# A change to a kernel

A Trainium2 kernel in raw Bass. Each change is traced through the code before it is run; then its result is given, and at the end why.

## The inputs

From the reference program:

~~~python
D_MODEL = 1024
BATCH = 1
SEQ = 512
DEPTH = 1
HEAD_DIM = 64
N_MOBA_HEADS = 6
N_FOX_HEADS = 6
CONV_CH = 256
MOBA_W = N_MOBA_HEADS * HEAD_DIM
FOX_W = N_FOX_HEADS * HEAD_DIM
MIX_W = MOBA_W + FOX_W + CONV_CH
SPLIT_SIZES = [MOBA_W, MOBA_W, MOBA_W, FOX_W, FOX_W, FOX_W, N_FOX_HEADS, CONV_CH, CONV_CH, CONV_CH]
IN_W = int(sum(SPLIT_SIZES))
SPLIT_IDX = [int(v) for v in np.cumsum(SPLIT_SIZES)[:-1]]
MOBA_BLOCK = 256
MOBA_TOPK = 3
MOBA_Q_CHUNK = 32
FOX_Q_BLOCK = 128
CONV_WIDTH = 3
REL_BUCKETS = 32
REL_MAX_DIST = 128
D_FF = -(-8 * D_MODEL // (3 * 256)) * 256
RMS_EPS = 1e-6
kernel_name = "hybrid_moba_fox_shortconv_block"
_drawn_inputs = setup_inputs
def setup_inputs(seed: int = 0) -> dict:
    key = jax.random.key(seed)
    ks = jax.random.split(key, 14)
    f32 = jnp.float32
    nrm = lambda k, shape, s: (jax.random.normal(k, shape, f32) * s).astype(f32)
    return {
        "x": nrm(ks[0], (BATCH, SEQ, D_MODEL), 1.0),
        "w_in": nrm(ks[1], (DEPTH, D_MODEL, IN_W), D_MODEL ** -0.5),
        "b_f": 2.0 + nrm(ks[2], (DEPTH, N_FOX_HEADS), 0.1),
        "conv_w": nrm(ks[3], (DEPTH, CONV_WIDTH, CONV_CH), CONV_WIDTH ** -0.5),
        "w_out": nrm(ks[4], (DEPTH, MIX_W, D_MODEL), MIX_W ** -0.5),
        "rel_bias": nrm(ks[5], (REL_BUCKETS, N_MOBA_HEADS), 0.5),
        "g_pre_mix": 1.0 + nrm(ks[6], (DEPTH, D_MODEL), 0.05),
        "g_post_mix": 1.0 + nrm(ks[7], (DEPTH, D_MODEL), 0.05),
        "g_pre_ffn": 1.0 + nrm(ks[8], (DEPTH, D_MODEL), 0.05),
        "g_post_ffn": 1.0 + nrm(ks[9], (DEPTH, D_MODEL), 0.05),
        "w_gate": nrm(ks[10], (DEPTH, D_MODEL, D_FF), D_MODEL ** -0.5),
        "w_up": nrm(ks[11], (DEPTH, D_MODEL, D_FF), D_MODEL ** -0.5),
        "w_down": nrm(ks[12], (DEPTH, D_FF, D_MODEL), D_FF ** -0.5),
    }
def setup_inputs(seed=0):
    import zlib
    import numpy as np
    out = dict(_drawn_inputs(seed))
    spreads = {}
    factors = {'b_f': 18.787}
    for name, (base, spread) in spreads.items():
        noise = np.random.default_rng([zlib.crc32(name.encode()), seed]).standard_normal(out[name].shape)
        drawn = base * np.exp(spread * noise) if base else spread * noise
        out[name] = __import__('jax').numpy.asarray(drawn.astype(out[name].dtype))
    for name, factor in factors.items():
        out[name] = (out[name] * factor).astype(out[name].dtype)
    return out
~~~

## The kernel

This version passes the check below. Parts that the changes do not touch are left out, as marked.

~~~python
from contextlib import ExitStack
import concourse.bass as bass
from concourse import mybir
ALU = mybir.AluOpType
ACT = mybir.ActivationFunctionType
F32 = mybir.dt.float32
F32R = mybir.dt.float32r
BF16 = mybir.dt.bfloat16
P = 128
SEQ = 512
D = 1024
TT = SEQ // P
KT = D // P
DH = 64
N_MOBA = 6
N_FOX = 6
PAIRS = (N_MOBA + N_FOX) // 2
MOBA_PAIRS = N_MOBA // 2
CONV_CH = 256
D_FF = 2816
FT = D_FF // P
# ... lines 22 to 24 left out
SCALE = DH ** -0.5
MASKED = -1.0e30
BUCKETS = 32
REL = 640
LO_COL = 32
U_WOUT = 24
U_GU = U_WOUT + KT
# ... lines 32 to 39 stand in the diff
HALF = SEQ // 2
HK = KT // 2
# ... lines 42 to 47 left out
PROJ = (0, 1)
SBANK = (2, 3)
TBANK = (4, 5)
OBANK = 6
VTBANK = 7
# ... lines 53 to 59 stand in the diff
F_GROUP = 3
CONV_GROUP = group(PAIRS, 0)
GROUPS = CONV_GROUP + 6
WOUT_SLOT = ("ext0", 0, 1, 2, 3, "ext1", "ext2", "ext3")
def unit_group(u):
    return group(u // 3, u % 3)
def slot_groups(u):
    if u < U_WOUT:
        return unit_group(u - 4) + 1
    slot = WOUT_SLOT[u - U_WOUT]
# ... lines 70 to 88 left out
def hybrid_block(nc, x, w_in_units, w_f, b_f, conv_w, w_out, rel_bias, bucket_onehot, g_pre_mix, g_post_mix,
                 g_pre_ffn, g_post_ffn, w_gate_units, w_up_units, w_down, out):
    rel_rows = nc.dram_tensor("rel_rows", (N_MOBA, REL), F32, kind="Internal")
    cum_rows = nc.dram_tensor("cum_rows", (N_FOX, SEQ), F32, kind="Internal")
    x1_rows = nc.dram_tensor("x1_rows", (SEQ, D), F32, kind="Internal")
    with ExitStack() as ctx:
        def sem(name):
            return ctx.enter_context(nc.semaphore(name))
        base = (nc.sbuf_base + 63) // 64 * 64
        KB = 1024
        def at(name, offset, shape, dt=F32):
            return nc.alloc_sbuf_tensor_at(name, shape, dt, offset=base + offset)
        o = 0
        x_sb = at("x_sb", o, [P, TT, D])
        h2_f = [at(f"h2_f{t}", o + 4 * KB * t, [P, KT, P]) for t in range(TT)]; o += 16 * KB
        hn_hi = at("hn_hi", o, [P, KT, SEQ], F32R)
# ... lines 105 to 118 stand in the diff
        o += 32 * KB
        raw = [at(f"raw{n}", o + 4 * KB * n, [P, KT, P]) for n in range(RAW)]; o += 4 * KB * RAW
        w_hi = [at(f"w_hi{n}", o + 8 * KB * n, [P, KT, P], F32R) for n in range(4)]
        w_lo = [at(f"w_lo{n}", o + 8 * KB * n + 4 * KB, [P, KT, P], F32R) for n in range(4)]; o += 32 * KB
# ... lines 123 to 141 left out
        bias = at("bias", a + 62 * KB, [P, 2, 2, SEQ])
# ... lines 143 to 147 left out
        mix_y = at("mix_y", a + 16 * KB, [P, 2, D])
        g_post_mix_b = at("g_post_mix_b", a + 56 * KB, [P, D])
# ... lines 150 to 168 stand in the diff
        ident = at("ident", o, [P, P]); o += 512
        ident_b = at("ident_b", o, [P, P], BF16); o += 256
# ... lines 171 to 174 left out
        wf_hl = at("wf_hl", o, [P, KT, LO_COL + N_FOX], F32R); o += 1216
        eps = at("eps", o, [P, 1]); o += 32
# ... lines 177 to 184 stand in the diff
        row_sum = at("row_sum", o, [P, STEPS]); o += 192
        row_inv = at("row_inv", o, [P, STEPS]); o += 192
# ... lines 187 to 194 left out
        bank = ctx.enter_context(nc.psum_tensor("bank", [P, 8, SEQ], F32))
# ... lines 196 to 206 left out
        out_done = sem("out_done")
# ... lines 208 to 211 left out
        sq_done = sem("sq_done")
        std_done = sem("std_done")
# ... lines 214 to 218 left out
        hi_done = sem("hi_done")
        lo_done = sem("lo_done")
# ... lines 221 to 251 left out
        mix_normed = sem("mix_normed")
# ... lines 253 to 256 left out
        h2_lo = sem("h2_lo")
        gate_done = sem("gate_done")
# ... lines 259 to 268 stand in the diff
        y_done = sem("y_done")
        x1_out = [sem(f"x1_out{t}") for t in range(TT)]
        x1_back = sem("x1_back")
# ... lines 272 to 278 left out
        form_lo_done = sem("form_lo_done")
        prod = sem("prod")
        s1_done = sem("s1_done")
        post = sem("post")
# ... lines 283 to 290 stand in the diff
            return raw[u][:, :, :].rearrange("p (h k) n -> p h k n", h=2)
        def split_slot(u):
            if U_WOUT <= u < U_GU:
                slot = WOUT_SLOT[u - U_WOUT]
                if isinstance(slot, int):
                    return w_hi[slot], w_lo[slot]
# ... lines 297 to 304 stand in the diff
        def _(sp):
            def load(u, src, free_value=None):
                if free_value is not None:
                    sp.wait_ge(lo_done, free_value)
                sp.dma_start(raw[u % RAW][:, :, :], src).then_inc(raw_in[u % RAW], 16)
            def unit(w, n):
                return w[n].rearrange("p (k n) -> p k n", n=P)
            def rows(w, k):
                return w[P * k:P * (k + 1), :].rearrange("p (k n) -> p k n", n=P)
            for t in range(TT):
                sp.dma_start(x_sb[:, t, :], x[P * t:P * (t + 1), :]).then_inc(x_in[t], 16)
            load(0, unit(w_in_units, 0))
            sp.dma_start(g_mix_c[:, :], g_pre_mix).then_inc(small_in, 16)
            sp.dma_start(bf_c[:, :], b_f).then_inc(small_in, 16)
# ... lines 319 to 321 left out
            sp.dma_start(relb[0:BUCKETS, :], rel_bias).then_inc(tables_in, 16)
            sp.dma_start(onehot[:, :], bucket_onehot).then_inc(tables_in, 16)
            sp.dma_start(wf_raw[:, :, :], w_f).then_inc(wf_in, 16)
            for u in range(3, U_WOUT):
                load(u, unit(w_in_units, u), u - RAW + 1 if u >= RAW else None)
            for n, k in enumerate(WOUT_ORDER):
                load(U_WOUT + n, rows(w_out, k), U_WOUT + n - RAW + 1)
            for j in range(2 * PLAIN + 4):
                load(U_GU + j, unit((w_gate_units, w_up_units)[j % 2], j // 2), U_GU + j - RAW + 1)
            with sp.Fori(1, SP_PAIRS // 2) as i:
                for par in range(2):
                    sp.wait_ge(form_lo_done, i * 8 + 4 * (par - 1))
# ... lines 334 to 356 stand in the diff
            nc.gpsimd.memset(ident[:, :], 1.0).then_inc(consts_done, 1)
            nc.gpsimd.memset(ident_b[:, :], 1.0).then_inc(consts_done, 1)
# ... lines 359 to 373 left out
            def load_bias(p):
# ... lines 375 to 381 left out
                for h in range(2):
                    if p < MOBA_PAIRS:
                        src = bass.AP(rel_rows, (2 * p + h) * REL, [[1, P], [1, SEQ]])
                    else:
                        src = bass.AP(cum_rows, (2 * (p - MOBA_PAIRS) + h) * SEQ, [[0, P], [1, SEQ]])
# ... lines 387 to 405 left out
            def token_sums(c):
                first, second = h2_f[c], h2_f[c + 2]
# ... lines 408 to 418 left out
            def weight_sums(par, read):
# ... lines 420 to 422 left out
                a11 = gate[:, 0:HK, :]
                a21, a22 = up[:, 0:HK, :], up[:, HK:KT, :]
                nc.gpsimd.tensor_tensor(sum_f[:, 0, :, :], a21, a22, ALU.add).then_inc(form_sum, 1)
                nc.gpsimd.tensor_tensor(sum_f[:, 2, :, :], a11, a21, ALU.subtract).then_inc(form_sum, 1)
# ... lines 427 to 433 left out
            pool.wait_ge(form_lo_done, H3B + 1)
            weight_sums(1, raw_count(1))
            with pool.Fori(1, SP_PAIRS // 2) as i:
                for par in range(2):
                    pool.wait_ge(form_lo_done, i * 8 + (4 * par - 4 + H3B + 1))
# ... lines 439 to 447 stand in the diff
                hi, _ = split_slot(u)
                v = u if value is None else value
                act_e.wait_ge(raw_in[u % RAW], 16 * (v // RAW + 1) if value is None else value)
                nc.scalar.copy(hi[:, :, :], raw[u % RAW][:, :, :]).then_inc(hi_done, 1)
            def sum_squares(n, t, src, junk):
                nc.scalar.activation(junk, src, ACT.Square, accum_out=sumsq[:, n, t:t + 1]).then_inc(sq_done, 1)
                act_e.wait_ge(sq_done, norm_no(n, t))
                nc.scalar.activation(std[:, n, t:t + 1], sumsq[:, n, t:t + 1], ACT.Sqrt, bias=eps[:, :],
                                     scale=1.0 / D).then_inc(std_done, 1)
            nc.scalar.preload_act_table(ACT.Sqrt)
# ... lines 458 to 463 left out
            for k in range(KT):
                act_e.wait_ge(xT_done, k + 1)
                nc.scalar.activation(hn_hi[:, k, :], bank[:, XT_BANKS[k], :], ACT.Copy,
                                     scale=g_mix_c[:, k:k + 1]).then_inc(hn_hi_done, 1)
# ... lines 468 to 474 left out
            def evac_hi(G):
# ... lines 476 to 483 left out
                dst = (q_hl, k_hl)[j][p % 2]
                for h in range(2):
                    last = nc.scalar.activation(dst[0:DH, h, :], bank[DH * h:DH * (h + 1), PROJ[G % 2], :], ACT.Copy,
                                                scale=SCALE if j == 0 else 1.0)
# ... lines 488 to 565 left out
            def evac_h2(t):
                for b in range(2):
                    act_e.wait_ge(h2T_done, 2 * t + b + 1)
                    src = bank[:, TBANK[b], :].rearrange("p (k q) -> p k q", q=P)
# ... lines 570 to 572 left out
                    nc.scalar.copy(h2_f[t][:, 4 * b:4 * b + 4, :], src).then_inc(h2_f_done, 1)
            for t in range(TT):
                if t == TT - 1:
                    for n in range(2):
                        act_e.wait_ge(mix_unit_used, 4 + n)
                        split(U_GU + 2 + n)
# ... lines 579 to 582 left out
                sum_squares(SQ2, t, bank[:, b:b + 2, :].rearrange("p a n -> p (a n)"), mix_sq[:, :])
                act_e.wait_ge(x1_done, t + 1)
                sum_squares(SQ3, t, x_sb[:, t, :], mix_sq[:, :])
            evac_h2(TT - 1)
# ... lines 587 to 595 stand in the diff
                act_e.wait_ge(raw_in[2 * par], read)
                nc.scalar.copy(form_hi[par][:, A11:A12 + 1, :, :], halves_of(2 * par)).then_inc(form_hi_done, 1)
            def sum_hi(par, first, count):
                if first == S3:
                    act_e.wait_ge(form_sum, count)
                act_e.wait_ge(form_rest_sum, count - (first == S1))
                nc.scalar.copy(form_hi[par][:, first:first + 2, :, :], sum_f[:, first - S1:first - S1 + 2, :, :]
                               ).then_inc(form_hi_done, 1)
            def up_hi(par, read):
                act_e.wait_ge(raw_in[2 * par + 1], read)
                nc.scalar.copy(form_hi[par][:, A22, :, :], raw[2 * par + 1][:, HK:KT, :]).then_inc(form_hi_done, 1)
            def silu_second(q, par):
                act_e.wait_ge(post, q * 5 + (C12 + 1))
# ... lines 609 to 629 left out
            for n in (T2, T3, T1, T4):
                nc.scalar.copy(tok_hi[:, n, :, :], tok_f[:, n, :, :]).then_inc(tok_hi_done, 1)
            for f in range(PLAIN):
                silu(f, f)
            def turn(q, par):
                more = not isinstance(q, int) or q < LAST_Q
                if more:
                    if isinstance(q, int) and q == 0:
                        act_e.wait_ge(h2_lo, 2 * TT)
                        act_e.wait_ge(up_done, PLAIN)
# ... lines 640 to 656 stand in the diff
            with act_e.Fori(1, SP_PAIRS // 2 - 1) as i:
                for par in range(2):
                    turn(i * 2 + par, par)
# ... lines 660 to 710 stand in the diff
                dve.wait_ge(std_done, norm_no(n, t))
                nc.vector.reciprocal(rstd[:, n, t:t + 1], std[:, n, t:t + 1]).then_inc(rstd_done, 1)
                dve.wait_ge(rstd_done, norm_no(n, t))
            nc.vector.memset(relb[BUCKETS:BUCKETS + 1, :], MASKED).then_inc(after_set, 1)
            for t in range(TT):
                inverse_std(SQ1, t)
                nc.vector.tensor_scalar(xn[:, t, :], x_sb[:, t, :], rstd[:, SQ1, t:t + 1], None,
                                        ALU.mult).then_inc(xn_done, 1)
# ... lines 719 to 732 left out
            def conv_tail(G):
                c, m = divmod(G - CONV_GROUP, 3)
                src = bank[:, PROJ[G % 2], :]
# ... lines 736 to 924 left out
            def form_rest(q, par, part):
# ... lines 926 to 930 left out
                else:
                    first = S1 if part == H3A else S3
                    src, sl = sum_f[:, first - S1:first - S1 + 2, :, :], slice(first, first + 2)
# ... lines 934 to 952 left out
            def product_of(q, par):
                dve.wait_ge(post, q * 5 + (C21 + 1))
                dve.wait_ge(silu_done, q * 2 + (PLAIN + 2))
                dst = act[:, q + PLAIN, :] if isinstance(q, int) else \
                    act[:, bass.ds(q + PLAIN, 1), :].rearrange("p o n -> p (o n)")
                nc.vector.tensor_tensor(dst, up_sb[:, par, :], silu_g[:, par, :], ALU.mult).then_inc(act_done, 1)
            def sum_v6(q, par):
                dve.wait_ge(s1_done, q + 1)
                dve.wait_ge(prod, q * 7 + (P6 + 1))
                nc.vector.tensor_tensor(sp_v6[:, :], bank[:, SBANKS[par][1], 0:HALF], sp_s1[:, :], ALU.add
                                        ).then_inc(post, 1)
            def sum_v67(q, par):
                dve.wait_ge(prod, q * 7 + (P7 + 1))
                dve.wait_ge(post, q * 5 + (V6 + 1))
                nc.vector.tensor_tensor(sp_v67[:, :], bank[:, SBANKS[par][2], 0:HALF], sp_v6[:, :], ALU.add
                                        ).then_inc(post, 1)
            def up_second(q, par):
                dve.wait_ge(prod, q * 7 + (P5 + 1))
                dve.wait_ge(post, q * 5 + (V67 + 1))
                nc.vector.tensor_tensor(up_sb[:, par, HALF:SEQ], bank[:, SBANKS[par][3], 0:HALF], sp_v67[:, :],
                                        ALU.add).then_inc(post, 1)
            def up_first(q, par):
# ... lines 975 to 986 stand in the diff
            for part in (H3A, H3B, H2):
                form_rest(0, 0, part)
            for m, n in enumerate((T2, T3, T1, T4)):
                dve.wait_ge(tok_hi_done, m + 1)
                nc.vector.tensor_tensor(tok_lo[:, n, :, :], tok_f[:, n, :, :], tok_hi[:, n, :, :], ALU.subtract
                                        ).then_inc(tok_lo_done, 1)
            for f in range(PLAIN):
                gated(f)
            def turn(q, par):
                more = not isinstance(q, int) or q < LAST_Q
                before = not isinstance(q, int) or q >= 1
                if before:
                    gate_second(q - 1, 1 - par)
                if more:
# ... lines 1001 to 1021 stand in the diff
                up_first(q, par)
            for q in range(2):
                turn(q, q)
            with dve.Fori(1, SP_PAIRS // 2 - 1) as i:
                for par in range(2):
                    turn(i * 2 + par, par)
            for q in (LAST_Q - 1, LAST_Q):
# ... lines 1029 to 1070 stand in the diff
                (sh, sl), (mh, ml) = st, mv
                nc.tensor.matmul(out_ap, sh, mh, start=first, stop=False)
                nc.tensor.matmul(out_ap, sh, ml, start=False, stop=False)
                return nc.tensor.matmul(out_ap, sl, mh, start=False, stop=last)
            pe.wait_ge(consts_done, 5)
            for t in range(TT):
                pe.wait_ge(xn_done, t + 1)
                for k in range(6):
                    mm = nc.tensor.transpose(bank[:, XT_BANKS[k], P * t:P * (t + 1)],
                                             xn[:, t, P * k:P * (k + 1)], ident[:, :])
                    if t == TT - 1:
                        mm.then_inc(xT_done, 1)
            def proj_step(G, u, k):
# ... lines 1084 to 1087 left out
                hi, lo = w_hi[u % 4], w_lo[u % 4]
                mm = product(bank[:, PROJ[G % 2], :], (hi[:, k, :], lo[:, k, :]), (hn_hi[:, k, :], hn_lo[:, k, :]),
# ... lines 1090 to 1098 left out
            def pass_of(j, ks, weight, part, first=False, last=False):
                for k in ks:
                    mm = nc.tensor.matmul(bank[:, PROJ[j], :], weight[j][:, k, :], part[:, k, :],
# ... lines 1102 to 1105 left out
            for k in early:
# ... lines 1107 to 1111 left out
                if 1 <= k <= 2:
                    for t in range(TT):
                        mm = nc.tensor.transpose(bank[:, XT_BANKS[5 + k], P * t:P * (t + 1)],
# ... lines 1115 to 1279 left out
            def block_product(bank_no, par, form, mv, first):
                for k in range(HK):
                    st = form_hi[par][:, form, k, :], form_lo[par][:, form, k, :]
                    (sh, sl), (mh, ml) = st, mv(k)
                    out_ap = bank[:, bank_no, 0:HALF]
                    nc.tensor.matmul(out_ap, sh, mh, start=first and k == 0, stop=False, skip_group_check=True)
                    nc.tensor.matmul(out_ap, sh, ml, start=False, stop=False, skip_group_check=True)
                    mm = nc.tensor.matmul(out_ap, sl, mh, start=False, stop=k == HK - 1, skip_group_check=True)
# ... lines 1288 to 1292 left out
            def pair(q, par):
# ... lines 1294 to 1314 left out
                block_product(a_bank, par, A12, direct(HK, 0), False)
                pe.wait_ge(form_lo_done, q * 4 + (H2 + 1))
                if first_pair:
                    pe.wait_ge(tok_lo_done, 4)
                pe.wait_ge(post, q * 5 + (V67 + 1))
                block_product(d_bank, par, A22, tokens(T4), False)
                pe.wait_ge(post, q * 5 + (C22 + 1))
                block_product(c_bank, par, S4, direct(HK, HALF), False)
            for q in range(2):
                pair(q, q)
# ... lines 1325 to 1365 stand in the diff
    dist = np.maximum(np.arange(REL) - (P - 1), 0)
    exact = BUCKETS // 2
    far = np.log(np.maximum(dist, 1).astype(np.float32) / np.float32(exact)) / np.float32(math.log(128 / exact))
    large = np.minimum(exact + (far * np.float32(BUCKETS - exact)).astype(np.int32), BUCKETS - 1)
    bucket = np.where(dist < exact, dist, large)
    bucket = np.where(np.arange(REL) < P - 1, BUCKETS, bucket)
    return (np.arange(BUCKETS + 1)[:, None] == bucket[None, :]).astype(np.float32)
def kernel(x, w_in, b_f, conv_w, w_out, rel_bias, g_pre_mix, g_post_mix, g_pre_ffn, g_post_ffn, w_gate, w_up,
           w_down):
# ... lines 1375 to 1377 left out
    def units(w):
# ... lines 1379 to 1407 left out
    for name, a in arrays.items():
        a = np.ascontiguousarray(a)
        ins[f"in_{name}"] = a
        args.append(nc.dram_tensor(f"in_{name}", a.shape, mybir.dt.from_np(a.dtype), kind="ExternalInput").ap())
# ... lines 1412 to 1415 left out
~~~

## The check

Each version is built for the chip and then run in the instruction-level simulator with its race detector on. The run must end, and the outputs must be finite and agree with the reference within bounds. A version can fail by a data race, a semaphore race, a deadlock, NaN or inf, wrong values, a read of memory that it has not written, or a refusal by the build. The simulator fills memory that was never written with NaN and refuses most reads of bytes that still belong to an earlier tile.

## Change 1, to the kernel above

~~~diff
--- before.py
+++ after.py
@@ -32,8 +32,18 @@
 U_DOWN = U_GU + 2 * FT
 WOUT_ORDER = [6, 0, 1, 2, 3, 4, 7, 5]
 RAW = 4
-LOOP_DOWN = 16
-LAST = FT - LOOP_DOWN
+DK = FT // 2
+DOWN_PRODUCTS = 7
+DOWN_GROUPS = ((3, 5), (5, 7), (7, 9), (9, 11), (0, 2), (2, 3))
+DG = len(DOWN_GROUPS)
+DOWN_SPLITS = DOWN_PRODUCTS * DG
+DSLOTS = 4
+A_BANK, B_BANK, C_BANK = 0, 2, 4
+DOWN_CHAIN = ((A_BANK, True), (C_BANK, True), (A_BANK, False), (C_BANK, False), (A_BANK, False), (B_BANK, True),
+              (A_BANK, False))
+DOWN_SOURCE = (("x", "in", 1), ("x", "added", 1), ("x", "added", 2), ("y", "in", 1), ("y", "added", 1), ("y", "in", 2),
+               ("x", "added", 3))
+TAIL_GROUP = 2
 PLAIN = 2
 SP_PAIRS = FT - PLAIN
 LAST_Q = SP_PAIRS - 1
@@ -53,7 +63,6 @@
 XT_BANKS = (2, 3, 4, 5, 6, 7, 2, 3)
 MIX_BANKS = (2, 0, 2, 0)
 GU_BANKS = ((6, 7), (2, 3))
-DOWN_BANKS = (0, 4, 6, 2)
 STEPS = 8 * PAIRS
 def group(p, j):
     return j if p == 0 else 4 + 3 * (p - 1) + j
@@ -105,14 +114,9 @@
         hn_lo = at("hn_lo", o + 16 * KB, [P, KT, SEQ], F32R)
         sp_s1, sp_v6, sp_v67, sp_g2 = (at(name, o + (2 * k + 1) * KB, [P, HALF])
                                        for k, name in enumerate(("sp_s1", "sp_v6", "sp_v67", "sp_g2")))
-        last3 = o
-        lact_hi = at("lact_hi", o + 8 * KB, [P, LAST, SEQ], F32R)
-        lact_lo = at("lact_lo", o + 20 * KB, [P, LAST, SEQ], F32R); o += 32 * KB
+        o += 32 * KB
         cat_hi = at("cat_hi", o, [P, KT, SEQ], F32R)
         cat_lo = at("cat_lo", o + 16 * KB, [P, KT, SEQ], F32R)
-        last_at = [o, o + 8 * KB, o + 16 * KB, last3]
-        last_hi = [at(f"last_hi{n}", last_at[n], [P, KT, P], F32R) for n in range(4)]
-        last_lo = [at(f"last_lo{n}", last_at[n] + 4 * KB, [P, KT, P], F32R) for n in range(4)]
         tok_hi = at("tok_hi", o, [P, 4, HK, HALF], F32R)
         tok_f = at("tok_f", o + 16 * KB, [P, 4, HK, HALF])
         tok_lo = at("tok_lo", o + 16 * KB, [P, 4, HK, HALF], F32R)
@@ -150,19 +154,27 @@
         g_pre_ffn_b = at("g_pre_ffn_b", a + 60 * KB, [P, D])
         mix_sq = at("mix_sq", a + 64 * KB, [P, D])
         act = at("act", a, [P, FT, SEQ])
-        silu_g = at("silu_g", a + 58 * KB, [P, 2, SEQ])
-        for n, where in enumerate((a + 48 * KB, 72 * KB)):
-            last_hi.append(at(f"last_hi{4 + n}", where, [P, KT, P], F32R))
-            last_lo.append(at(f"last_lo{4 + n}", where + 4 * KB, [P, KT, P], F32R))
+        silu_g = at("silu_g", a + 59 * KB, [P, 2, SEQ])
         form_hi = [at("form_hi0", 96 * KB, [P, 7, HK, P], F32R), at("form_hi1", 0, [P, 7, HK, P], F32R)]
         form_lo = [at("form_lo0", a + 44 * KB, [P, 7, HK, P], F32R), at("form_lo1", 112 * KB, [P, 7, HK, P], F32R)]
-        sum_f = at("sum_f", a + 62 * KB, [P, 4, HK, P])
-        act_hi = at("act_hi", a + 62 * KB, [P, 2, SEQ], F32R)
-        act_lo = at("act_lo", a + 66 * KB, [P, 2, SEQ], F32R)
-        g_post_ffn_b = at("g_post_ffn_b", a + 56 * KB, [P, D])
-        ff_y = at("ff_y", a, [P, TT, D])
-        ff_sq = at("ff_sq", a + 16 * KB, [P, D])
-        o = a + 70 * KB
+        sum_f = at("sum_f", a + 63 * KB, [P, 4, HK, P])
+        down_x = at("down_x", 74 * KB, [P, DK, SEQ])
+        down_y = at("down_y", 48 * KB, [P, DK, SEQ])
+        down_s = at("down_s", 0, [P, DK, HALF])
+        da_hi = [at("da_hi0", 96 * KB, [P, DK, HALF], F32R), at("da_hi1", 16 * KB, [P, DK, HALF], F32R)]
+        da_lo = [at("da_lo0", a + 44 * KB, [P, DK, HALF], F32R), at("da_lo1", 27 * KB, [P, DK, HALF], F32R)]
+        dw_hi = [at(f"dw_hi{n}", where, [P, 2, SEQ], F32R)
+                 for n, where in enumerate((107 * KB, a + 67 * KB, 112 * KB, 120 * KB))]
+        dw_lo = [at(f"dw_lo{n}", where, [P, 2, SEQ], F32R)
+                 for n, where in enumerate((a + 63 * KB, a + 55 * KB, 116 * KB, 124 * KB))]
+        c21 = at("c21", 11 * KB, [P, 2, SEQ])
+        c11 = at("c11", 38 * KB, [P, 2, SEQ])
+        c12 = at("c12", 42 * KB, [P, 2, SEQ])
+        c22 = at("c22", 70 * KB, [P, 2, SEQ])
+        x1_sb = at("x1_sb", 48 * KB, [P, TT, D])
+        g_post_ffn_b = at("g_post_ffn_b", a + 59 * KB, [P, D])
+        ff_sq = at("ff_sq", a + 71 * KB, [P, SEQ])
+        o = a + 71 * KB
         up_sb = at("up_sb", o, [P, 2, SEQ])
         probs.append(at("probs2", o, [P, SEQ])); o += 2 * KB
         o_top = at("o_top", o, [DH, SEQ]); o += 2 * KB
@@ -177,8 +189,8 @@
         bf_c = at("bf_c", o, [N_FOX, 1]); o += 32
         relb = at("relb", o, [BUCKETS + 1, N_MOBA]); o += 32
         sumsq = at("sumsq", o, [P, 4, TT]); o += 64
-        half_sum = at("half_sum", o, [P, 2]); o += 32
-        half_eps = at("half_eps", o, [P, 1]); o += 32
+        half_sum = at("half_sum", o, [P, TT, 2]); o += 32
+        half_eps = at("half_eps", o, [P, TT]); o += 32
         std = at("std", o, [P, 4, TT]); o += 64
         rstd = at("rstd", o, [P, 4, TT]); o += 64
         neg_max = at("neg_max", o, [P, STEPS]); o += 192
@@ -259,10 +271,19 @@
         up_done = sem("up_done")
         silu_done = sem("silu_done")
         act_done = sem("act_done")
-        act_hi_done = sem("act_hi_done")
-        act_lo_done = sem("act_lo_done")
-        down_done = sem("down_done")
+        down_in = {"x": [sem(f"down_x_in{g}") for g in range(DG)], "y": [sem(f"down_y_in{g}") for g in range(DG)]}
+        down_added = {"x": [sem(f"down_x_added{g}") for g in range(DG)],
+                      "y": [sem(f"down_y_added{g}") for g in range(DG)]}
+        down_sum = sem("down_sum")
+        da_hi_done = sem("da_hi_done")
+        da_lo_done = sem("da_lo_done")
+        dw_hi_done = sem("dw_hi_done")
+        dw_lo_done = sem("dw_lo_done")
+        dw_used = sem("dw_used")
         down_tile = sem("down_tile")
+        kept = sem("kept")
+        joined = sem("joined")
+        half_sq_done = sem("half_sq_done")
         half_eps_done = sem("half_eps_done")
         half_scaled = sem("half_scaled")
         ff_normed = sem("ff_normed")
@@ -283,8 +304,25 @@
         SQ1, SQ2, SQ3, SQ4 = range(4)
         def norm_no(n, t):
             return {SQ1: t + 1, SQ2: TT + 2 * t + 1, SQ3: TT + 2 * t + 2, SQ4: 3 * TT + t + 1}[n]
-        def nth(u):
-            return u + 1 if u < U_DOWN else u + 1 - 2 * SP_PAIRS
+        def down_block(f_half, n_half, g):
+            k0, k1 = DOWN_GROUPS[g]
+            return w_down[P * (DK * f_half + k0):P * (DK * f_half + k1),
+                          SEQ * n_half:SEQ * (n_half + 1)].rearrange("(k p) n -> p k n", p=P)
+        def down_raw(s):
+            n, g = divmod(s, DG)
+            which, by, count = DOWN_SOURCE[n]
+            k0, k1 = DOWN_GROUPS[g]
+            return ((down_x, down_y)[which == "y"][:, k0:k1, :], (down_in if by == "in" else down_added)[which][g],
+                    16 * count)
+        def down_form(n):
+            first, second = slice(0, HALF), slice(HALF, SEQ)
+            if n == 0:
+                return act[:, 0:DK, first]
+            if n == 5:
+                return act[:, DK:FT, first]
+            if n == 6:
+                return act[:, DK:FT, second]
+            return down_s[:, :, :]
         def raw_count(q):
             return 16 * ((U_GU + 2 * PLAIN + 2 * q) // RAW + 1)
         def halves_of(u):
@@ -297,8 +335,6 @@
                 return ext_hi[int(slot[3])], ext_lo[int(slot[3])]
             if U_GU <= u < U_GU + 2:
                 return fst_hi[u - U_GU], fst_lo[u - U_GU]
-            if u >= U_DOWN + LOOP_DOWN:
-                return last_hi[u - U_DOWN - LOOP_DOWN], last_lo[u - U_DOWN - LOOP_DOWN]
             return w_hi[u % 4], w_lo[u % 4]
         block = ctx.enter_context(nc.Block())
         @block.sync
@@ -334,23 +370,31 @@
                     for n, w in enumerate((w_gate_units, w_up_units)):
                         load(U_GU + 2 * par + n,
                              w[bass.ds(i * 2 + (par + PLAIN), 1)].rearrange("o p (k n) -> (o p) k n", n=P))
-            for j in range(4):
-                sp.wait_ge(form_lo_done, 4 * (SP_PAIRS - 1 + j // 2))
-                load(U_DOWN + j, rows(w_down, j))
-            with sp.Fori(1, LOOP_DOWN // 4) as i:
-                for j in range(4):
-                    load(U_DOWN + j, w_down[bass.ds(i * (4 * P) + P * j, P), :].rearrange("p (k n) -> p k n", n=P),
-                         i * 4 + (nth(U_DOWN) + j - RAW))
-            for f in range(LOOP_DOWN, FT):
-                load(U_DOWN + f, rows(w_down, f), nth(U_DOWN + f) - RAW)
-            for t in range(TT - 1):
-                sp.wait_ge(y_done, t + 1)
-                sp.dma_start(out[P * t:P * (t + 1), :], ff_y[:, t, :]).then_inc(out_done, 16)
-            for h in range(2):
-                sp.wait_ge(y_done, TT + h)
-                sp.dma_start(out[P * (TT - 1):SEQ, SEQ * h:SEQ * (h + 1)], ff_y[:, TT - 1, SEQ * h:SEQ * (h + 1)]
-                             ).then_inc(out_done, 16)
-            sp.wait_ge(out_done, 16 * (TT + 1))
+            def load_down(which, f_half, n_half, g):
+                k0, k1 = DOWN_GROUPS[g]
+                dst = (down_x, down_y)[which == "y"]
+                sp.dma_start(dst[:, k0:k1, :], down_block(f_half, n_half, g)).then_inc(down_in[which][g], 16)
+            for g in range(DG):
+                if g % 2 == 0 and g < 4:
+                    sp.wait_ge(form_lo_done, 4 * (SP_PAIRS - 1 + g // 2))
+                if g == 4:
+                    sp.wait_ge(prod, 7 * SP_PAIRS)
+                load_down("x", 0, 0, g)
+            for g in range(DG):
+                load_down("y", 1, 1, g)
+            for g in range(DG):
+                sp.wait_ge(dw_lo_done, DG * 4 + g + 1)
+                load_down("y", 1, 0, g)
+            def store(n, t, h, src):
+                sp.wait_ge(y_done, n + 1)
+                sp.dma_start(out[P * t:P * (t + 1), SEQ * h:SEQ * (h + 1)], src).then_inc(out_done, 16)
+            for t in range(2):
+                store(2 * t, t, 0, c11[:, t, :])
+                store(2 * t + 1, t, 1, c12[:, t, :])
+            for t in range(2):
+                store(4 + 2 * t, 2 + t, 1, c22[:, t, :])
+                store(5 + 2 * t, 2 + t, 0, c21[:, t, :])
+            sp.wait_ge(out_done, 16 * 2 * TT)
         @block.gpsimd
         def _(pool):
             nc.gpsimd.memset(eps[:, :], EPS).then_inc(consts_done, 1)
@@ -439,9 +483,23 @@
                     weight_sums(par, i * 16 + raw_count(par))
             pool.wait_ge(act_done, FT)
             pool.dma_start(g_post_ffn_b[:, :], g_post_ffn.partition_broadcast(P)).then_inc(g_ffn_in, 16)
-            pool.wait_ge(prod, 7 * SP_PAIRS)
+            def add_down(which, f_half, n_half, n, g):
+                k0, k1 = DOWN_GROUPS[g]
+                dst = (down_x, down_y)[which == "y"]
+                pool.wait_ge(dw_lo_done, DG * n + g + 1)
+                pool.dma_start(dst[:, k0:k1, :], down_block(f_half, n_half, g), accum_op=ALU.add
+                               ).then_inc(down_added[which][g], 16)
+            for g in range(DG):
+                add_down("x", 0, 1, 0, g)
+            for g in range(DG):
+                add_down("x", 1, 1, 1, g)
+            for g in range(DG):
+                add_down("x", 1, 0, 2, g)
+            for g in range(DG):
+                add_down("y", 0, 1, 3, g)
+            pool.wait_ge(dw_lo_done, DG * 6)
             for t in range(TT):
-                pool.dma_start(x_sb[:, t, :], x1_rows.ap()[P * t:P * (t + 1), :]).then_inc(x1_back, 16)
+                pool.dma_start(x1_sb[:, t, :], x1_rows.ap()[P * t:P * (t + 1), :]).then_inc(x1_back, 16)
         @block.scalar
         def _(act_e):
             def split(u, value=None):
@@ -587,9 +645,23 @@
             def silu(f, par):
                 act_e.wait_ge(gate_done, f + 1)
                 nc.scalar.activation(silu_g[:, par, :], bank[:, GU_BANKS[par][0], :], ACT.Silu).then_inc(silu_done, 1)
-            def act_split(f, n):
-                dst = act_hi[:, n, :] if n < 2 else lact_hi[:, n - 2, :]
-                nc.scalar.copy(dst, act[:, f, :]).then_inc(act_hi_done, 1)
+            def down_hi(s):
+                src, sem_in, count = down_raw(s)
+                act_e.wait_ge(sem_in, count)
+                if s >= DSLOTS:
+                    act_e.wait_ge(dw_used, s - DSLOTS + 1)
+                k0, k1 = DOWN_GROUPS[s % DG]
+                nc.scalar.copy(dw_hi[s % DSLOTS][:, 0:k1 - k0, :], src).then_inc(dw_hi_done, 1)
+            def down_form_hi(n):
+                if 1 <= n <= 4:
+                    act_e.wait_ge(down_sum, n)
+                if n >= 2:
+                    act_e.wait_ge(dw_used, DG * (n - 1))
+                nc.scalar.copy(da_hi[n % 2][:, :, :], down_form(n)).then_inc(da_hi_done, 1)
+            def keep(n, dst):
+                b = DOWN_CHAIN[n][0]
+                act_e.wait_ge(dw_used, DG * (n + 1))
+                nc.scalar.copy(dst[:, :, :], bank[:, b:b + 2, :]).then_inc(kept, 1)
             def gate_hi(par, read, used):
                 if used is not None:
                     act_e.wait_ge(prod, used)
@@ -640,17 +712,15 @@
                     forms(q + 1, 1 - par, tail=False)
                 else:
                     act_e.wait_ge(prod, 7 * LAST_Q)
-                    split(U_DOWN)
-                    split(U_DOWN + 1)
                 if not isinstance(q, int) or q >= 1:
                     silu_second(q - 1, 1 - par)
                 keep_p1(q, par)
                 if more:
                     forms(q + 1, 1 - par, head=False)
                 else:
+                    down_form_hi(0)
                     act_e.wait_ge(form_lo_done, 4 * SP_PAIRS)
-                    for f in range(2):
-                        act_split(f, f)
+                    down_hi(0)
                 silu_first(q, par)
             for q in range(2):
                 turn(q, q)
@@ -660,51 +730,44 @@
             for q in (LAST_Q - 1, LAST_Q):
                 turn(q, q % 2)
             silu_second(LAST_Q, LAST_Q % 2)
+            down_hi(1)
             act_e.wait_ge(prod, 7 * SP_PAIRS)
-            split(U_DOWN + 2)
-            split(U_DOWN + 3)
-            act_e.wait_ge(act_done, FT)
-            def down_turn(i, j):
-                act_e.wait_ge(down_done, i * 4 + (j + 1))
-                split(U_DOWN + 4 + j, i * 16 + 16 * ((U_DOWN + 4) // RAW + 1))
-                if isinstance(i, int):
-                    act_split(4 * i + j + 2, j % 2)
-                else:
-                    nc.scalar.copy(act_hi[:, j % 2, :], act[:, bass.ds(i * 4 + (j + 2), 1), :].rearrange(
-                        "p o n -> p (o n)")).then_inc(act_hi_done, 1)
-            with act_e.Fori(0, LOOP_DOWN // 4 - 1) as i:
-                for j in range(4):
-                    down_turn(i, j)
-            for n in range(2):
-                f = LOOP_DOWN - 4 + n
-                act_e.wait_ge(down_done, f + 1)
-                act_split(f + 2, n)
-                split(U_DOWN + LOOP_DOWN + n)
-            for n in range(LAST):
-                act_split(LOOP_DOWN + n, 2 + n)
-                if n + 2 < LAST:
-                    split(U_DOWN + LOOP_DOWN + n + 2)
-            for t in range(TT - 1):
+            keep_at = {DG + 4: (0, c11), 2 * DG + 4: (1, c22), 3 * DG + 4: (2, c12)}
+            for s in range(2, DOWN_SPLITS):
+                down_hi(s)
+                if s % DG == 3 and s // DG + 1 < DOWN_PRODUCTS:
+                    down_form_hi(s // DG + 1)
+                if s in keep_at:
+                    keep(*keep_at[s])
+            def half_square(n, t, h, src):
+                nc.scalar.activation(ff_sq[:, :], src, ACT.Square, accum_out=half_sum[:, t, h:h + 1]
+                                     ).then_inc(half_sq_done, 1)
+                act_e.wait_ge(half_sq_done, n + 1)
+            def first_half(n, t, h, src):
+                half_square(n, t, h, src)
+                nc.scalar.activation(half_eps[:, t:t + 1], half_sum[:, t, h:h + 1], ACT.Identity, bias=eps[:, :],
+                                     scale=1.0 / D).then_inc(half_eps_done, 1)
+            def second_half(n, t, h, src):
+                half_square(n, t, h, src)
+                act_e.wait_ge(half_eps_done, TT)
+                nc.scalar.activation(std[:, SQ4, t:t + 1], half_sum[:, t, h:h + 1], ACT.Sqrt,
+                                     bias=half_eps[:, t:t + 1], scale=1.0 / D).then_inc(std_done, 1)
+            act_e.wait_ge(joined, 2)
+            for t in range(2):
+                first_half(t, t, 1, c12[:, t, :])
+            for t in range(2):
+                first_half(2 + t, 2 + t, 1, c22[:, t, :])
+            act_e.wait_ge(joined, 3)
+            for t in range(2):
+                second_half(4 + t, t, 0, c11[:, t, :])
+            for t in range(2):
                 act_e.wait_ge(down_tile, t + 1)
-                b = DOWN_BANKS[t]
-                sum_squares(SQ4, t, bank[:, b:b + 2, :].rearrange("p a n -> p (a n)"), ff_sq[:, :])
-            t, b = TT - 1, DOWN_BANKS[TT - 1]
-            for h in range(2):
-                act_e.wait_ge(down_tile, TT + h)
-                nc.scalar.activation(ff_sq[:, 0:SEQ], bank[:, b + h, :], ACT.Square,
-                                     accum_out=half_sum[:, h:h + 1]).then_inc(sq_done, 1)
-                act_e.wait_ge(sq_done, norm_no(SQ4, t) + h)
-                if h == 0:
-                    nc.scalar.activation(half_eps[:, :], half_sum[:, 0:1], ACT.Identity, bias=eps[:, :],
-                                         scale=1.0 / D).then_inc(half_eps_done, 1)
-                    act_e.wait_ge(half_eps_done, 1)
-            nc.scalar.activation(std[:, SQ4, t:t + 1], half_sum[:, 1:2], ACT.Sqrt, bias=half_eps[:, :],
-                                 scale=1.0 / D).then_inc(std_done, 1)
+                second_half(6 + t, 2 + t, 0, bank[:, A_BANK + t, :])
         @block.vector
         def _(dve):
             def split(u, value=None):
                 hi, lo = split_slot(u)
-                dve.wait_ge(hi_done, nth(u) if value is None else value)
+                dve.wait_ge(hi_done, u + 1 if value is None else value)
                 nc.vector.tensor_tensor(lo[:, :, :], raw[u % RAW][:, :, :], hi[:, :, :],
                                         ALU.subtract).then_inc(lo_done, 1)
             def inverse_std(n, t):
@@ -975,12 +1038,36 @@
                 dve.wait_ge(prod, q * 7 + (P4 + 1))
                 nc.vector.tensor_tensor(up_sb[:, par, 0:HALF], bank[:, SBANKS[par][2], 0:HALF], sp_v6[:, :],
                                         ALU.add).then_inc(post, 1)
-            def act_split(f, n, count):
-                hi = act_hi[:, n, :] if n < 2 else lact_hi[:, n - 2, :]
-                lo = act_lo[:, n, :] if n < 2 else lact_lo[:, n - 2, :]
-                src = act[:, f, :] if isinstance(f, int) else act[:, bass.ds(f, 1), :].rearrange("p o n -> p (o n)")
-                dve.wait_ge(act_hi_done, count)
-                nc.vector.tensor_tensor(lo, src, hi, ALU.subtract).then_inc(act_lo_done, 1)
+            def down_lo(s):
+                k0, k1 = DOWN_GROUPS[s % DG]
+                src, _, _ = down_raw(s)
+                dve.wait_ge(dw_hi_done, s + 1)
+                nc.vector.tensor_tensor(dw_lo[s % DSLOTS][:, 0:k1 - k0, :], src, dw_hi[s % DSLOTS][:, 0:k1 - k0, :],
+                                        ALU.subtract).then_inc(dw_lo_done, 1)
+            def down_form_lo(n):
+                dve.wait_ge(da_hi_done, n + 1)
+                nc.vector.tensor_tensor(da_lo[n % 2][:, :, :], down_form(n), da_hi[n % 2][:, :, :], ALU.subtract
+                                        ).then_inc(da_lo_done, 1)
+            def down_sums(n):
+                a11, a12 = act[:, 0:DK, 0:HALF], act[:, DK:FT, 0:HALF]
+                a21, a22 = act[:, 0:DK, HALF:SEQ], act[:, DK:FT, HALF:SEQ]
+                if n >= 2:
+                    dve.wait_ge(down_sum, n - 1)
+                    dve.wait_ge(da_lo_done, n)
+                else:
+                    dve.wait_ge(act_done, FT)
+                in0, in1, op = {1: (a21, a22, ALU.subtract), 2: (down_s[:, :, :], a11, ALU.subtract),
+                                3: (down_s[:, :, :], a12, ALU.add), 4: (a11, a21, ALU.subtract)}[n]
+                nc.vector.tensor_tensor(down_s[:, :, :], in0, in1, op).then_inc(down_sum, 1)
+            def join(n, dst, from_bank_first, op, kept_no):
+                b = DOWN_CHAIN[n][0]
+                dve.wait_ge(dw_used, DG * (n + 1))
+                dve.wait_ge(kept, kept_no)
+                for t in range(2):
+                    pair_in = bank[:, b + t, :], dst[:, t, :]
+                    in0, in1 = pair_in if from_bank_first else pair_in[::-1]
+                    last = nc.vector.tensor_tensor(dst[:, t, :], in0, in1, op)
+                last.then_inc(joined, 1)
             second_sum(0, 0)
             form_rest(0, 0, H1)
             fourth_sum(0, 0)
@@ -1001,21 +1088,18 @@
                     second_sum(q + 1, 1 - par)
                     form_rest(q + 1, 1 - par, H1)
                     fourth_sum(q + 1, 1 - par)
-                else:
-                    split(U_DOWN)
-                    split(U_DOWN + 1)
                 if before:
                     product_of(q - 1, 1 - par)
                 sum_v6(q, par)
                 if more:
                     form_rest(q + 1, 1 - par, H3A)
                 else:
-                    act_split(0, 0, 1)
+                    down_form_lo(0)
                 sum_v67(q, par)
                 if more:
                     form_rest(q + 1, 1 - par, H3B)
                 else:
-                    act_split(1, 1, 2)
+                    down_lo(0)
                 up_second(q, par)
                 if more:
                     form_rest(q + 1, 1 - par, H2)
@@ -1029,42 +1113,45 @@
                 turn(q, q % 2)
             gate_second(LAST_Q, LAST_Q % 2)
             product_of(LAST_Q, LAST_Q % 2)
-            split(U_DOWN + 2)
-            split(U_DOWN + 3)
-            with dve.Fori(0, LOOP_DOWN // 4 - 1) as i:
-                for j in range(4):
-                    split(U_DOWN + 4 + j, i * 4 + nth(U_DOWN + 4 + j))
-                    act_split(i * 4 + (j + 2), j % 2, i * 4 + (j + 3))
-            for n in range(2):
-                f = LOOP_DOWN - 2 + n
-                act_split(f, n, f + 1)
-                split(U_DOWN + LOOP_DOWN + n)
-            for n in range(LAST):
-                act_split(LOOP_DOWN + n, 2 + n, LOOP_DOWN + n + 1)
-                if n + 2 < LAST:
-                    split(U_DOWN + LOOP_DOWN + n + 2)
+            down_lo(1)
+            for s in range(2, DOWN_SPLITS):
+                n, g = divmod(s, DG)
+                down_lo(s)
+                if g == 2 and n + 1 <= 4:
+                    down_sums(n + 1)
+                if g == 4:
+                    if n + 1 < DOWN_PRODUCTS:
+                        down_form_lo(n + 1)
+                    if n == 4:
+                        join(3, c12, True, ALU.subtract, 3)
+                    if n == 5:
+                        join(4, c22, False, ALU.subtract, 2)
+            join(5, c11, True, ALU.add, 1)
             dve.wait_ge(g_ffn_in, 16)
-            dve.wait_ge(act_lo_done, FT)
+            g_half = [g_post_ffn_b[:, SEQ * h:SEQ * (h + 1)] for h in range(2)]
+            dve.wait_ge(joined, 3)
+            for t in range(2):
+                nc.vector.tensor_tensor(c22[:, t, :], c22[:, t, :], g_half[1], ALU.mult).then_inc(half_scaled, 1)
             dve.wait_ge(x1_back, 16 * TT)
-            for t in range(TT - 1):
+            for t in range(2):
                 inverse_std(SQ4, t)
-                b = DOWN_BANKS[t]
-                nc.vector.scalar_tensor_tensor(out=ff_y[:, t, :], in0=bank[:, b:b + 2, :].rearrange("p a n -> p (a n)"),
-                                               scalar=rstd[:, SQ4, t:t + 1], in1=g_post_ffn_b[:, :], op0=ALU.mult,
-                                               op1=ALU.mult).then_inc(ff_normed, 1)
-                dve.wait_ge(ff_normed, t + 1)
-                nc.vector.tensor_tensor(ff_y[:, t, :], ff_y[:, t, :], x_sb[:, t, :], ALU.add).then_inc(y_done, 1)
-            t, b = TT - 1, DOWN_BANKS[TT - 1]
-            halves = (slice(0, SEQ), slice(SEQ, D))
-            for h, c in enumerate(halves):
-                dve.wait_ge(sq_done, norm_no(SQ4, t) + h)
-                nc.vector.tensor_tensor(ff_y[:, t, c], bank[:, b + h, :], g_post_ffn_b[:, c], ALU.mult
+                for h, c in enumerate((c11, c12)):
+                    nc.vector.scalar_tensor_tensor(out=c[:, t, :], in0=c[:, t, :], scalar=rstd[:, SQ4, t:t + 1],
+                                                   in1=g_half[h], op0=ALU.mult, op1=ALU.mult).then_inc(ff_normed, 1)
+                for h, c in enumerate((c11, c12)):
+                    dve.wait_ge(ff_normed, 2 * t + h + 1)
+                    nc.vector.tensor_tensor(c[:, t, :], c[:, t, :], x1_sb[:, t, SEQ * h:SEQ * (h + 1)], ALU.add
+                                            ).then_inc(y_done, 1)
+            for t in range(2):
+                dve.wait_ge(half_sq_done, 7 + t)
+                nc.vector.tensor_tensor(c21[:, t, :], bank[:, A_BANK + t, :], g_half[0], ALU.mult
                                         ).then_inc(half_scaled, 1)
-            inverse_std(SQ4, t)
-            dve.wait_ge(half_scaled, 2)
-            for c in halves:
-                nc.vector.scalar_tensor_tensor(out=ff_y[:, t, c], in0=ff_y[:, t, c], scalar=rstd[:, SQ4, t:t + 1],
-                                               in1=x_sb[:, t, c], op0=ALU.mult, op1=ALU.add).then_inc(y_done, 1)
+                inverse_std(SQ4, 2 + t)
+                dve.wait_ge(half_scaled, 3 + t)
+                for h, c in ((1, c22), (0, c21)):
+                    nc.vector.scalar_tensor_tensor(out=c[:, t, :], in0=c[:, t, :], scalar=rstd[:, SQ4, 2 + t:3 + t],
+                                                   in1=x1_sb[:, 2 + t, SEQ * h:SEQ * (h + 1)], op0=ALU.mult,
+                                                   op1=ALU.add).then_inc(y_done, 1)
         @block.tensor
         def _(pe):
             def product(out_ap, st, mv, first, last):
@@ -1325,41 +1412,46 @@
             with pe.Fori(1, SP_PAIRS // 2) as i:
                 for par in range(2):
                     pair(i * 2 + par, par)
-            def down(units, acts, t, first, last, halves=range(2)):
-                for h in halves:
-                    c = slice(4 * h, 4 * h + 4)
-                    mm = product(bank[:, DOWN_BANKS[t] + h, :],
-                                 (acts[0][:, P * t:P * (t + 1)], acts[1][:, P * t:P * (t + 1)]),
-                                 (units[0][:, c, :].rearrange("p k n -> p (k n)"),
-                                  units[1][:, c, :].rearrange("p k n -> p (k n)")), first, last)
+            def down_mm(n, k, slot, j, t, first, last):
+                b = DOWN_CHAIN[n][0]
+                (sh, sl), (mh, ml) = (da_hi[n % 2], da_lo[n % 2]), (dw_hi[slot], dw_lo[slot])
+                tokens_of = slice(P * t, P * (t + 1))
+                out_ap = bank[:, b + t, :]
+                nc.tensor.matmul(out_ap, sh[:, k, tokens_of], mh[:, j, :], start=first and DOWN_CHAIN[n][1],
+                                 stop=False, skip_group_check=True)
+                nc.tensor.matmul(out_ap, sh[:, k, tokens_of], ml[:, j, :], start=False, stop=False,
+                                 skip_group_check=True)
+                return nc.tensor.matmul(out_ap, sl[:, k, tokens_of], mh[:, j, :], start=False, stop=last,
+                                        skip_group_check=True)
+            def down_group(n, g, ts):
+                s = DG * n + g
+                k0, k1 = DOWN_GROUPS[g]
+                for k in range(k0, k1):
+                    for t in ts:
+                        mm = down_mm(n, k, s % DSLOTS, k - k0, t, g == 0 and k == k0, g == DG - 1 and k == k1 - 1)
                 return mm
-            pe.wait_ge(mix_normed, TT)
-            def down_turn(j, count, first):
-                pe.wait_ge(act_lo_done, count)
-                for t in range(TT):
-                    if first and t == 2:
-                        pe.wait_ge(silu_done, 2 * LAST_Q + PLAIN + 1)
-                        pe.wait_ge(post, 5 * SP_PAIRS)
-                    mm = down((w_hi[j], w_lo[j]), (act_hi[:, j % 2, :], act_lo[:, j % 2, :]), t, first, False)
-                mm.then_inc(down_done, 1)
             pe.wait_ge(silu_done, 2 * LAST_Q + PLAIN - 1)
             pe.wait_ge(post, 5 * LAST_Q)
-            for j in range(4):
-                pe.wait_ge(lo_done, nth(U_DOWN + j))
-                down_turn(j, j + 1, j == 0)
-            with pe.Fori(1, LOOP_DOWN // 4) as i:
-                for j in range(4):
-                    pe.wait_ge(lo_done, i * 4 + nth(U_DOWN + j))
-                    down_turn(j, i * 4 + (j + 1), False)
-            for t in range(TT):
-                for halves in ((range(2),) if t < TT - 1 else ((0,), (1,))):
-                    for n in range(LAST):
-                        if t == 0:
-                            pe.wait_ge(lo_done, nth(U_DOWN + LOOP_DOWN + n))
-                            pe.wait_ge(act_lo_done, LOOP_DOWN + n + 1)
-                        mm = down((last_hi[n], last_lo[n]), (lact_hi[:, n, :], lact_lo[:, n, :]), t, False,
-                                  n == LAST - 1, halves)
-                    mm.then_inc(down_tile, 1)
+            for n in range(DOWN_PRODUCTS):
+                pe.wait_ge(da_lo_done, n + 1)
+                if 2 <= n <= 4:
+                    pe.wait_ge(kept, n - 1)
+                if n == 5:
+                    pe.wait_ge(silu_done, 2 * LAST_Q + PLAIN + 1)
+                    pe.wait_ge(post, 5 * SP_PAIRS)
+                if n == 6:
+                    pe.wait_ge(joined, 2)
+                for g in range(DG):
+                    if n == DOWN_PRODUCTS - 1 and g >= TAIL_GROUP:
+                        break
+                    pe.wait_ge(dw_lo_done, DG * n + g + 1)
+                    down_group(n, g, range(2)).then_inc(dw_used, 1)
+            for t in range(2):
+                for g in range(TAIL_GROUP, DG):
+                    if t == 0:
+                        pe.wait_ge(dw_lo_done, DG * (DOWN_PRODUCTS - 1) + g + 1)
+                    mm = down_group(DOWN_PRODUCTS - 1, g, (t,))
+                mm.then_inc(down_tile, 1)
 def bucket_table():
     import math
     import numpy as np
~~~

### Trace

1. The hunks in order.
   - Constants: DK=11, DG=6 column groups, 7 products, DSLOTS=4, A/B/C banks 0/2/4. `LOOP_DOWN` and `DOWN_BANKS` go.
   - SBUF: `lact_*`, `last_*`, `act_hi/lo` and `ff_y` go. `silu_g` moves to a+59K, `sum_f` to a+63K and the tail to a+71K. New are `down_x` 74-96K, `down_y` 48-70K, `down_s` 0-11K, `da_*`, `dw_*`, c11/c12/c21/c22 and `x1_sb` 48K; `ff_sq` moves to a+71K.
   - `half_sum` and `half_eps` grow by token tile.
   - Semaphores: `down_in`, `down_added`, `down_sum`, `da_*`, `dw_*`, `kept`, `joined`, `half_sq_done`.
   - SP loads the weight blocks and stores half rows. Pool accumulates blocks by DMA and reloads x1.
   - ACT and DVE split weights and forms; they keep, join and normalise.
   - PE runs seven half-size products.

2. Is the algebra right? The left forms are A11, A21-A22, A21-A22-A11, that plus A12, A11-A21, A12, A22. The right forms are B11, +B12, +B22 (all in x), then B22, B12+B22, B21 (in y), then x with B21 added. Bank A after n=4 holds A21·B11 - A22(B11+B12+B22). Adding M6 gives A21·B11+A22·B21 = C21. `join(4, c22, False, ...)` gives M1 minus bank A = A21·B12+A22·B22. `join(3, c12, True, ...)` gives M1+M3-(M0+M2) = A11·B12+A12·B22. `join(5)` gives M0+M5. All four quadrants are right.

3. Do the block loads land on live bytes? `down_x` groups 0-3 cover chunks 3-10, bytes 80-96K, which are raw0 to raw3. Group 0 waits `form_lo_done` 76 (q=18 finished with raw0/1) and group 2 waits 80. Groups 4 and 5 lie at 74-80K over `tok_lo` and follow `prod` 140. `down_y` follows that on the same sequencer. No live bytes are hit.

4. Early slots: `down_form_hi(0)` writes 96-107K after ACT's `prod, 7 * LAST_Q`, so PE has finished form_hi0. `dw_hi0` is 107-111K and `dw_lo0` is a+63..67K over `sum_f`; ACT first waits `form_lo_done, 4 * SP_PAIRS`. Slots 2 and 3 (112-128K, over form_lo1) start at s=2, after ACT's `prod, 7 * SP_PAIRS`. `down_s` over form_hi1 is written after `down_lo(2)`, which needs the third `dw_hi_done`, so it is behind that same wait.

5. Slot reuse: `down_hi(4)` waits `dw_used` 1, s=22 waits 19, s=41 waits 38. PE increments 6·6+2 = 38 times, since the tail groups of n=6 signal `down_tile`. The last wait is just reachable. `da` slot n%2 waits DG*(n-1): 6 for n=2, 30 for n=6. These counts fit.

6. Can the order deadlock? At s=3 ACT needs `down_sum` 1, issued by DVE at s=2. At s=10 `down_hi` needs `dw_used` 7, so PE n=1 g0 needs `da_lo_done` 2 from DVE s=4. `keep(0)` follows at s=10 and releases PE n=2. `keep(1)` at s=16 and `keep(2)` at s=22 release n=3 and n=4. `join(3)` at s=28 needs 24 uses, `join(4)` at s=34 needs 30, and n=6 needs `joined` 2. Each supplier lies earlier, so no cycle appears.

7. Accumulating DMAs: group g of n=0 is added to only after `dw_lo_done` g+1, which follows both ACT's and DVE's reads. The next reader waits 16, 32, 48 on `down_added["x"][g]`. The Trainium skill's DMA page allows accumulation only on the GpSimd path and asks for completion of an earlier DMA on the same bytes; both hold. The reload of y waits `dw_lo_done` 25+g and its reader waits 32.

8. PSUM: n=0 and n=1 use banks 0,1 and 4,5 after the retained `silu_done` and `post` waits; n=5 takes 2,3 after the final counts. `kept` 1, 2, 3 guards each rewrite after a keep, and `joined` 2 guards n=6. Different engines are kept off one bank here.

9. The `x1_sb` reload into 48-64K waits `dw_lo_done` 36, the end of n=5, the last y reader. `g_post_ffn_b` over `silu_g` waits `act_done, FT`. Whether the tail shifted by 1 KB still fits cannot be totalled, since allocations are left out.

10. Tail, ACT side: after its loop it waits `joined` 2, squares c12 tiles 0 and 1, then runs `first_half(2 + t, 2 + t, 1, c22[:, t, :])`, an activation reading c22. Only afterwards does it wait `joined` 3. It signals the reads through `half_sq_done` 3 and 4.

11. Tail, DVE side: after `join(5, ...)` it waits `g_ffn_in` 16 and `joined` 3, then issues `tensor_tensor(c22[:, t, :], c22[:, t, :], g_half[1], ALU.mult)`, writing c22 in place. Does either wait cover ACT's squares? `joined` is raised by DVE itself and `g_ffn_in` by Pool's early DMA. `join(5)` waits `dw_used` 36 and `kept` 1, and `kept` 1 came at s=10. The last ACT signal DVE has consumed is `dw_hi_done` 42, raised before ACT's first square. DVE's first wait tied to the squares is `inverse_std(SQ4, 0)`, after the c22 writes.

12. Timing: once `dw_hi_done` 42 is out, DVE has `down_lo(41)`, two join operations of 512 columns and then the c22 writes. ACT has two Square/Identity rounds with waits before it reads c22. The two overlap readily, so the sum of squares may also take gain-scaled values. Nothing orders the read and the write even where the timing is kind.

13. Do the other tail buffers share this? c11 and c12 are rewritten after `inverse_std(SQ4, t)`, whose `std_done` follows both squares of that tile. c21 is made from bank A after `half_sq_done` 7+t, so ACT has left that bank. The final c22 rewrite follows `std_done`. Only the c22 gain multiply is bare.

14. Weighing: the arithmetic, slots, banks and waits close. ACT's read of c22 against DVE's in-place write has no ordering on any schedule. A race detector should report it before values are compared. The unseen space total is a lesser risk. The forecast is a data race on c22.

Verdict before the run: it fails with a data race (chance of passing: 4 in 100).

### Result

The version failed with a data race.

~~~text
RaceCondition: Single-core race (core 0)
WRITE(c22_140) without proper synchronization with prior op READ(c22_140) which is Activation instruction #436, but this WRITE is only synchronized with Activation instructions through #431.
Prior Instruction I-1443 : ACT Activation out=[dt.float32@ff_sq_143_set:[[512, 128], [1, 512]], dt.float32@half_sum_158_set+5:[[8, 128], [1, 1]]] in=[dt.float32@c22_140_set:[[1024, 128], [1, 512]], 0, 1, 0] func=ActivationFunctionType.Square  update:S[half_sq_done]++1
Current Instruction I-2680 : DVE TensorTensor wait:S[joined]>=3 out=[dt.float32@c22_140_set:[[1024, 128], [1, 512]]] in=[dt.float32@c22_140_set:[[1024, 128], [1, 512]], dt.float32@g_post_ffn_b_142_set+512:[[1024, 128], [1, 512]]] op=AluOpType.mult  update:S[half_scaled]++1
~~~

## Trying a fix

Step 11 found it. The message's read, `half_sum` +5, is t=2, h=1: ACT's square of `c22` tile 0, `half_sq_done` 3. DVE's write waits only on `joined` 3. Tile 1 needs `half_sq_done` 4. The repair waits for 3 + t before each multiply.

~~~diff
--- before.py
+++ after.py
@@ -1132,4 +1132,5 @@
             dve.wait_ge(joined, 3)
             for t in range(2):
+                dve.wait_ge(half_sq_done, 3 + t)
                 nc.vector.tensor_tensor(c22[:, t, :], c22[:, t, :], g_half[1], ALU.mult).then_inc(half_scaled, 1)
             dve.wait_ge(x1_back, 16 * TT)
~~~

Each multiply now follows the square that reads its tile. ACT reaches counts 3 and 4 after `joined` 2 alone, so the wait closes no cycle, and later increments follow the counted ones on ACT. The other tail rewrites already wait on `std_done` or `half_sq_done` 7 + t. Space totals are unchanged, and the build accepted them. What remains is a fault that the race hid: the store order, or values outside the bounds. That weighs little. Chance of passing: 88 in 100.

The patched version passed the check.

The run confirms that the two waits close the race and that no second fault shows; the patched version was not run on a chip. The patch cures the fault. Each multiply waits only for the square of its own tile, so tile 0's multiply may still overlap tile 1's square, and all of the change stays. One wait for `half_sq_done` 4 before the loop would also order both.

## Why change 1 failed

The deciding rule is on the Trainium skill's architecture page: engines run in parallel unless a semaphore orders them, and unsynchronised concurrent access to the same memory is a real hazard.

Before the change no such pair existed. The gain multiply read the bank, wrote `ff_y`, which ACT never read, and waited on `sq_done`. A chip could square gain-scaled values and get a wrong norm (not run).

The trace in hindsight. The forecast was right, and step 11 decided it. A false phrase, in step 1: "DG=6 column groups". `DOWN_GROUPS` cuts the 11 contraction chunks, rows of `w_down`; the columns are cut by `n_half`. The verdict does not rest on it. The slot counts of step 5, the chain of step 6, the waits of step 7 and the algebra of step 2 recount as written. Step 9's space doubt rested on left-out allocations; the patched version leaves the allocations as they are and passed, so they build. Step 13's claim that only the c22 multiply is bare fits the pass, since the patch adds a wait there alone.

To carry over. When a tail step rewrites a buffer in place while another engine still reads it for a statistic, check that some wait of the writer follows that read, either on an increment the reader makes once the read is done or through a chain of waits that starts there. A wait on an increment that the reader made before the read does not order the two, and a wait on a count that the writer itself raises adds no order against the reader.
